# A change to a kernel

A Trainium2 kernel in Tile. Each change is traced through the code before it is run; then its result is given, and at the end why.

## The inputs

From the reference program:

~~~python
D_MODEL = 1024
BATCH = 1
SEQ = 256
DEPTH = 2
CHUNK = 64
HEAD_DIM = 64
N_SELF_HEADS = 12
N_DIFF_HEADS = 6
N_MEM_HEADS = 4
N_MEM = 256
SELF_WIDTH = N_SELF_HEADS * HEAD_DIM
MEM_WIDTH = N_MEM_HEADS * HEAD_DIM
IN_WIDTH = 3 * SELF_WIDTH + MEM_WIDTH
LEFT_CHUNKS = 8
BAND = (LEFT_CHUNKS + 1) * CHUNK
REL_CLIP = 128
N_REL = 2 * REL_CLIP + 1
Q_BLOCK = 128
D_FF = 2816
ROPE_THETA = 10000.0
EPS = 1e-6
NEG_INF = -1e30
N_MIXERS = 2
N_A_LAYERS = (DEPTH + 1) // 2
N_B_LAYERS = DEPTH // 2
DEPTH_2 = 1
N_MIXERS_2 = 3
N_LAYERS_A = len(range(0, DEPTH_2, N_MIXERS_2))
N_LAYERS_B = len(range(1, DEPTH_2, N_MIXERS_2))
N_LAYERS_C = len(range(2, DEPTH_2, N_MIXERS_2))
DEEPNORM_ALPHA = (2.0 * DEPTH_2) ** 0.25
DEEPNORM_BETA = (8.0 * DEPTH_2) ** -0.25
LN_EPS = 1e-5
A_HEADS = 8
A_HEAD_DIM = D_MODEL // A_HEADS
MOBA_BLOCK = 256
MOBA_TOPK = 3
MOBA_Q_CHUNK = 16
REL_BUCKETS = 32
REL_MAX_DIST = 128
B_GROUPS = 8
B_WIDTH = 2 * D_MODEL
B_CHUNK = 128
C_HEADS = 4
C_CHUNK = 64
def setup_inputs(seed=0):
    out = dict(first_inputs(seed))
    for name, value in second_inputs(seed + 1).items():
        if name != "x":
            out[name + "_2"] = value
    return out
def setup_inputs(seed=0):
    import zlib
    import numpy as np
    out = dict(_drawn_inputs(seed))
    spreads = {}
    factors = {'mem_norm': 6.696,
     'mem_q_norm': 8.0,
     'mem_k_norm': 8.0,
     'a_q_norm': 4.641,
     'a_k_norm': 6.18,
     'b_q_norm': 2.953,
     'b_k_norm': 2.827,
     'b_lambda_k1': 2.8,
     'b_lambda_k2': 2.752,
     'b_subln': 3.146,
     'moe_b_router_2': 2.833,
     'moe_b_gate_up_2': 8.0,
     'moe_b_down_2': 8.0}
    for name, (base, spread) in spreads.items():
        noise = np.random.default_rng([zlib.crc32(name.encode()), seed]).standard_normal(out[name].shape)
        drawn = base * np.exp(spread * noise) if base else spread * noise
        out[name] = __import__('jax').numpy.asarray(drawn.astype(out[name].dtype))
    for name, factor in factors.items():
        out[name] = (out[name] * factor).astype(out[name].dtype)
    return out
~~~

## The kernel

This version passes the check below. Parts that the changes do not touch are left out, as marked.

~~~python
import math
from contextlib import ExitStack
import numpy as np
import concourse.bass as bass
import concourse.tile as tile
from concourse import mybir
from concourse.masks import make_identity
F32 = mybir.dt.float32
F32R = mybir.dt.float32r
BF16 = mybir.dt.bfloat16
I32 = mybir.dt.int32
U32 = mybir.dt.uint32
AF = mybir.ActivationFunctionType
ALU = mybir.AluOpType
AX = mybir.AxisListType
PSUM = bass.MemoryType.PSUM
P = 128
D = 1024
KD = D // P
T = 256
NT = T // P
FF = 2816
FG = 256
NFG = FF // FG
RING = 4
RINGS = {"early": 4, "more": 1, "xt": 2, "merge": 2, "ring": RING, "parts": 6, "moe": 2}
NE = 32
LEAD = 2
EG = 2
GATHERED = 4
SLOTS = 64
AWAY = 1000.0
ROOT = (256.0 / 3) ** 2
ALPHA = 2.0 ** 0.25
BEGIN = ("t00 x00 x01 x02 x03 t01 x04 x05 x06 x07 w00 w01 w02 w03 r0 w10 t10 x10 x11 x12 x13 "
         "w11 t11 x14 x15 x16 x17 w12 w13 r1")
ORDER = (
# ... lines 38 to 42 left out
class Net:
    def __init__(self, tc, a):
        self.tc, self.nc, self.a = tc, tc.nc, a
        self.uid = 0
    def setup(self, ctx):
        nc, a = self.nc, self.a
        pool = lambda name, bufs, **kw: ctx.enter_context(self.tc.tile_pool(name=name, bufs=bufs, **kw))
# ... lines 50 to 55 left out
        self.smalls = pool("smalls", 8)
# ... lines 57 to 59 left out
        self.ps_tr = pool("ps_tr", 2, space=PSUM)
# ... lines 61 to 70 left out
    def pool(self, name, bufs, **kw):
        return self.tc.tile_pool(name=self.nm(name), bufs=bufs, reuse_waits="tile", **kw)
    def one(self, shape, name, dt=F32):
        return self.t(self.const, shape, dt, name)
    def mix_consts(self):
        nc, a = self.nc, self.a
        self.hgains = self.one([P, 6], "hgains")
        nc.sync.dma_start(self.hgains, a["h_gain"])
        for i in (0, 1, 4):
            g = self.hgain(i)
            nc.vector.tensor_scalar_mul(g, g, 0.125)
        self.sgain = self.one([P, 1], "sgain")
        nc.sync.dma_start(self.sgain, a["sub_gain"])
        nc.vector.tensor_scalar_mul(self.sgain, self.sgain, 1.0 - (0.8 - 0.6 * math.exp(-0.3)))
    def nm(self, base):
        self.uid += 1
        return f"{base}_{self.uid}"
    def t(self, pool, shape, dt, tag, bufs=None):
        kw = {} if bufs is None else {"bufs": bufs}
        return pool.tile(shape, dt, tag=tag, name=self.nm(tag), **kw)
    def scr(self, cols=512):
        return self.t(self.scratch, [P, 512], F32, "s")[:, :cols]
    def small(self, cols=1, dt=F32):
        return self.t(self.smalls, [P, cols], dt, f"c{cols}", bufs=8)
    def dgain(self, i):
        return self.dgains[:, i * KD:(i + 1) * KD]
    def hgain(self, i):
        return self.hgains[:, i:i + 1]
    def pair(self, pool):
        both = self.t(pool, [P, 2, KD, P], F32R, "w")
        return both[:, 0], both[:, 1]
    def load(self, src, pieces=1):
        raw = self.t(self.ring, [P, 2048], F32, "w")
        n = 2048 // pieces
        for i in range(pieces):
            self.nc.sync.dma_start(raw[:, i * n:(i + 1) * n], src[:, i * n:(i + 1) * n])
        return raw
    def split_steps(self, raw, pool=None):
        pool = pool or self.parts
        hi = self.t(pool, [P, 2048], F32R, "hi")
        lo = self.t(pool, [P, 2048], F32R, "lo")
        shared = self.shared
        def piece(i):
            s = slice(i * 512, (i + 1) * 512)
            self.nc.scalar.activation(hi[:, s], raw[:, s], AF.Copy)
            engine = self.nc.gpsimd if shared and i == 2 else self.nc.vector
            engine.tensor_tensor(lo[:, s], raw[:, s], hi[:, s].bitcast(F32), op=ALU.subtract)
        return (hi, lo), [lambda i=i: piece(i) for i in range(4)]
    def split(self, raw, pool=None):
        parts, steps = self.split_steps(raw, pool)
        for step in steps:
            step()
        return parts
    def unit(self, src, pool=None):
        return self.split(self.load(src), pool)
    def mm3(self, out, lh, ll, rh, rl, start, stop):
        mm = self.nc.tensor.matmul
        mm(out, lh, rh, start=start, stop=False)
        mm(out, lh, rl, start=False, stop=False)
        mm(out, ll, rh, start=False, stop=stop)
    def half_product(self, ps, xT, w, half, js=range(4)):
        hi, lo = xT
        wh, wl = w
        for j in js:
            s = slice(j * 512, (j + 1) * 512)
            self.mm3(ps, hi[:, j], lo[:, j], wh[:, s], wl[:, s], half == j == 0, half == 1 and j == 3)
    def project(self, xT, units):
        ps = self.t(self.ps_mm, [P, 512], F32, "mm")
        for half in range(2):
            self.half_product(ps, [z[:, 4 * half:4 * half + 4] for z in xT], units[half], half)
        return ps
    def rsqrt_steps(self, v, cols=1, tag=None):
        nc = self.nc
        y = self.small(cols) if tag is None else self.t(self.smalls, [P, cols], F32, tag)
        t = self.small(cols)
        def square():
            if cols == 1:
                return [lambda: nc.vector.scalar_tensor_tensor(t, y, v, y, op0=ALU.mult, op1=ALU.mult)]
            return [lambda: nc.vector.tensor_mul(t, y, v), lambda: nc.vector.tensor_mul(t, t, y)]
        step = lambda out, a, c, b, op: lambda: nc.vector.scalar_tensor_tensor(out, a, c, b, op0=op, op1=ALU.mult)
        return y, [lambda: nc.vector.tensor_scalar(y.bitcast(I32), v.bitcast(I32), -0.5, float(0x5F3759DF - (1 << 31)),
                                                   op0=ALU.mult, op1=ALU.add),
                   *square(), step(y, t, 3.0, y, ALU.subtract),
                   *square(), step(t, t, 40.0 / 3, t, ALU.subtract), step(y, t, 80.0, y, ALU.add)]
    def rsqrt(self, v, cols=1, tag=None):
        y, steps = self.rsqrt_steps(v, cols, tag)
        for step in steps:
            step()
        return y
    def rstd(self, x, eps):
        nc = self.nc
        ss = self.small()
        v = self.small()
        junk = self.t(self.scratch, [P, D], BF16, "s")
        nc.scalar.activation(junk, x, AF.Square, accum_out=ss)
        nc.vector.tensor_scalar(v, ss, ROOT / D, ROOT * eps, op0=ALU.mult, op1=ALU.add)
        return self.rsqrt(v, 1, "rs")
    def parts_of(self, ps, hi, lo, gain):
        nc = self.nc
        if gain is None:
            nc.scalar.activation(hi, ps, AF.Copy)
            nc.vector.tensor_sub(lo, ps, hi.bitcast(F32))
            return
        for j in range(ps.shape[1]):
            nc.scalar.activation(hi[:, j], ps[:, j], AF.Copy, scale=gain[:, j:j + 1])
        for j in range(ps.shape[1]):
            nc.vector.scalar_tensor_tensor(lo[:, j], ps[:, j], gain[:, j:j + 1], hi[:, j].bitcast(F32),
                                           op0=ALU.mult, op1=ALU.subtract)
    def transposed(self, src, hi, lo, gain=None):
        for h in range(2):
            self.transposed_half(src, hi, lo, gain, h)
    def transposed_half(self, src, hi, lo, gain, h):
        ps = self.t(self.ps_tr, [P, 4, P], F32, "tr")
        for j in range(4):
            k = 4 * h + j
            self.nc.tensor.transpose(ps[:, j], src[:, k * P:(k + 1) * P], self.ident)
        sl = slice(4 * h, 4 * h + 4)
        self.parts_of(ps, hi[:, sl], lo[:, sl], None if gain is None else gain[:, sl])
# ... lines 189 to 192 left out
        def turn(t, h):
            ps[t, h] = self.t(self.ps_tr, [P, 4, P], F32, "tr")
            for j in range(4):
                k = 4 * h + j
                nc.tensor.transpose(ps[t, h][:, j], self.x[t][:, k * P:(k + 1) * P], self.ident)
        def chunk(t, k):
            hi, lo = (z[:, k] for z in xT[t])
            src, g = ps[t, k // 4][:, k % 4], gain[:, k:k + 1]
            nc.scalar.activation(hi, src, AF.Copy, scale=g)
            nc.vector.scalar_tensor_tensor(lo, src, g, hi.bitcast(F32), op0=ALU.mult, op1=ALU.subtract)
        def rstd(t):
            rs[t] = self.rstd(self.x[t], 1e-6)
# ... lines 205 to 213 left out
    def enter(self, t, gain):
        hi, lo = self.pair(self.xt)
        self.transposed(self.x[t], hi, lo, gain)
        return (hi, lo), None if gain is None else self.rstd(self.x[t], 1e-6)
    def ffn(self, ins, gu, dn, then, hooks={}):
        with self.pool("ffp", 4) as self.ffp, self.pool("dparts", 2) as self.dparts:
            return self.ffn_body(ins, gu, dn, then, hooks)
    def ffn_body(self, ins, gu, dn, then, hooks):
        nc = self.nc
        acc = [[self.t(self.ps_acc, [P, 512], F32, f"acc{t}{h}") for h in range(2)] for t in range(NT)]
        guw, dnw, act, actT = {}, {}, {}, {}
        def gate_up(g, t):
            xT, rs = ins[t]
            ps = self.project(xT, guw[g])
            si, av = self.scr(FG), self.scr(FG)
            nc.scalar.activation(si, ps[:, :FG], AF.Silu, scale=rs)
            nc.vector.scalar_tensor_tensor(av, ps[:, FG:], rs, si, op0=ALU.mult, op1=ALU.mult)
            act[g, t] = av
        def turn(g, t, pool=None):
            ps = self.t(self.ps_tr, [P, 4, P], F32, "tr")
            for j in range(2):
                nc.tensor.transpose(ps[:, j], act[g, t][:, j * P:(j + 1) * P], self.ident)
            if pool is None:
                hi, lo = (self.t(self.ffp, [P, 2, P], F32R, "a" + p) for p in "hl")
            else:
                both = self.t(pool, [P, 2, 2, P], F32R, "s")
                hi, lo = both[:, 0], both[:, 1]
            self.parts_of(ps[:, :2], hi, lo, None)
            actT[g, t] = hi, lo
        def down(g, t):
            hi, lo = actT[g, t]
            wh, wl = dnw[g]
            for h in range(2):
                for j in range(2):
                    s = slice(j * D + h * 512, j * D + (h + 1) * 512)
                    self.mm3(acc[t][h], hi[:, j], lo[:, j], wh[:, s], wl[:, s],
                             g == 0 and j == 0, g == NFG - 1 and j == 1)
        def leave(t):
            for h in range(2):
                xs = self.x[t][:, h * 512:(h + 1) * 512]
                nc.vector.scalar_tensor_tensor(xs, acc[t][h], 0.5, xs, op0=ALU.mult, op1=ALU.add)
# ... lines 255 to 283 left out
        def second():
            down(last, 1)
            leave(1)
            return then(1)
        return [first, second]
    def head_norm(self, raw, heads, dh, eps=1e-6, pool=False):
        nc = self.nc
        sq = self.scr(heads * dh).rearrange("p (h d) -> p h d", h=heads)
        nc.gpsimd.tensor_tensor(sq, raw, raw, op=ALU.mult)
        v = self.small(heads)
        nc.vector.tensor_reduce(v, sq, axis=AX.X, op=ALU.add)
        nc.vector.tensor_scalar(v, v, ROOT / dh, ROOT * eps, op0=ALU.mult, op1=ALU.add)
        r = self.rsqrt(v, heads)
        engine = nc.gpsimd if pool else nc.vector
        engine.tensor_tensor(raw, raw, r.unsqueeze(2).to_broadcast([P, heads, dh]), op=ALU.mult)
    def turn_heads(self, raw, n, outs):
        nc = self.nc
        ps = self.t(self.ps_tr, [P, 4, P], F32, "tr")
        for j in range(n):
            nc.tensor.transpose(ps[:, j], raw[:, j * P:(j + 1) * P], self.ident)
        for first, count, dest, scale in outs:
            nc.scalar.activation(dest, ps[:, first:first + count], AF.Copy, scale=scale)
    def scores(self, qT, kT, nk, dh):
        nc = self.nc
        sc = [self.t(self.ps_acc, [P, 2, 256], F32, f"acc0{s}") for s in range(2)]
        for p in range(2):
            for s in range(2):
                if dh == 64:
                    q, k = (z[s * 64:(s + 1) * 64, p] for z in (qT, kT))
                else:
                    q, k = qT[:, 2 * p + s], kT[:, 2 * p + s]
                nc.tensor.matmul(sc[s][:, p, :nk], q, k, start=True, stop=True)
        return sc
# ... lines 317 to 343 left out
    def turn_blocks(self, blocks, dest, vector):
        nc = self.nc
        ps = self.t(self.ps_tr, [P, 4, P], F32, "tr")
        for i, b in enumerate(blocks):
            nc.tensor.transpose(ps[:, i], b, self.ident)
        src = ps[:, :len(blocks)]
        if len(dest.shape) == 4:
            src = src.rearrange("p (a b) q -> p a b q", a=dest.shape[1])
        if vector:
            nc.vector.tensor_copy(dest, src)
        else:
            nc.scalar.activation(dest, src, AF.Copy)
    def turn_causal(self, e, t, heads, pT):
        for b in range(t + 1):
            self.turn_blocks([e[:, h, b * P:(b + 1) * P] for h in range(heads)], pT[:, :, t + b], b == 0)
    def weigh(self, pT, v, dh, o_hi, o_lo):
        nc = self.nc
        per = P // dh
# ... lines 362 to 372 left out
    def mem_enter(self, l):
        self.mem = []
        for t in range(NT):
            m = self.t(self.ffp, [P, D], F32, "mem", bufs=1)
            self.nc.sync.dma_start(m, self.a["mem"][t * P:(t + 1) * P])
            hi, lo = (self.t(self.ffp, [P, KD, P], F32R, f"mem{p}", bufs=2) for p in "hl")
            self.transposed(m, hi, lo, self.dgain(4 + l))
            self.mem.append(((hi, lo), self.rstd(m, 1e-6)))
# ... lines 381 to 407 left out
    def rope_tables(self):
        nc, a = self.nc, self.a
        S = self.scr
# ... lines 411 to 462 left out
    def merge_into(self, oT, w_out):
        self.oT, self.mps, self.mw, self.mu = oT, {}, w_out, {}
# ... lines 465 to 476 left out
    def mixer(self, l, ins, then):
        with self.pool("mix", 1) as self.mix, self.pool("att", 2) as self.att:
            return self.mixer_body(l, ins, then)
    def mixer_body(self, l, ins, then):
# ... lines 481 to 487 left out
        qT, kT, bias, pT, sums, w, raws, probs, outs = ({} for _ in range(9))
        w_in = a["w_in"][l]
        chunks = {0: 0, "m": 2, 1: 4, 2: 6}
        def dest(c):
            return [z[:, chunks[c]:chunks[c] + 2] for z in oT]
        def pj_mem_v(t):
            if t == 0:
                w["m"] = [self.unit(w_in[3, h]) for h in range(2)]
            xT, rs = ins[t]
            ps = self.project(xT, w["m"])
            raw = raws["m", t] = self.scr(256)
            nc.scalar.activation(raw, ps[:, :256], AF.Copy, scale=rs)
            nc.scalar.activation(v[:, t, :256], ps[:, 256:], AF.Copy, scale=rs)
            self.head_norm(raw.rearrange("p (h d) -> p h d", h=4), 4, 64)
        def pj_v(t):
            if t == 0:
                w["v"] = [self.unit(w_in[4, h]) for h in range(2)]
            xT, rs = ins[t]
            ps = self.project(xT, w["v"])
            nc.scalar.activation(v[:, t, 256:], ps, AF.Copy, scale=rs)
# ... lines 508 to 520 left out
        def turn(c, t):
            sl = slice(t * P, (t + 1) * P)
            if c == "m":
                self.turn_heads(raws[c, t], 2, [(0, 2, qmT[:, :, sl], self.hgain(l))])
                return
            if t == 0:
                qT[c] = self.t(self.mix, [P, 2, T], F32, "qT", bufs=2)
                kT[c] = self.t(self.mix, [P, 2, T], F32, "kT", bufs=2)
            gq, gk = (1.0, 1.0) if diff else (self.hgain(4), self.hgain(5))
            self.turn_heads(raws[c, t], 4, [(0, 2, qT[c][:, :, sl], gq), (2, 2, kT[c][:, :, sl], gk)])
# ... lines 531 to 589 left out
        def turn_out(c):
            ps = self.t(self.ps_tr, [P, 4, P], F32, "tr")
            for i in range(4):
                nc.tensor.transpose(ps[:, 2 * (i % 2) + i // 2], outs[c][:, i * P:(i + 1) * P], self.ident)
            ps = ps.rearrange("p (h t) q -> p h (t q)", t=NT)
            hi, lo = dest(c)
            nc.scalar.activation(hi, ps, AF.Copy, scale=self.sgain)
            nc.vector.scalar_tensor_tensor(lo, ps, self.sgain, hi.bitcast(F32), op0=ALU.mult, op1=ALU.subtract)
        def out_mem():
            ps = self.t(self.ps_acc, [P, 2, 256], F32, f"acc1{self.pv}")
            self.pv = 1 - self.pv
            for p in range(2):
                for s in range(2):
                    for b in range(2):
                        h = 2 * p + s
                        nc.tensor.matmul(ps[64 * s:64 * s + 64, p], self.vm[:, b, h * 64:(h + 1) * 64],
                                         pT["m"][p][:, s, b], start=b == 0, stop=b == 1)
            self.parts_of(ps, *dest("m"), None)
        def product(h, t):
            self.merge(h, t, range(4))
        def chunk(h, t, c):
            self.merge(h, t, (2 * c + 2, 2 * c + 3))
            if c == 2:
                xs = self.x[t][:, h * 512:(h + 1) * 512]
                nc.vector.tensor_add(xs, xs, self.mps[t, h])
        def enter(t):
            left.append(then(0) if t == 0 else lambda: then(1))
        def alone():
            self.shared = False
        left = []
# ... lines 620 to 688 left out
        def turn(c, t):
            g = c // 2
            sl = slice(t * P, (t + 1) * P)
            hs = slice(c % 2 * 2, c % 2 * 2 + 2)
            self.turn_heads(raws[c, t], 4, [(0, 2, qT[g][:, hs, sl], P ** -0.5), (2, 2, kT[g][:, hs, sl], 1.0)])
        def pj_v(c, t):
            if t == 0:
                w["v", c] = [self.unit(a["w_in2"][4 + c, h]) for h in range(2)]
            ps = self.project(ins[t][0], w["v", c])
            nc.scalar.activation(v[:, t, c * 512:(c + 1) * 512], ps, AF.Copy)
        def attend(c, t):
            nk = (t + 1) * P
            sc = self.scores(qT[c][:, :, t * P:(t + 1) * P], kT[c][:, :, :nk], nk, 128)
            probs[c, t], _ = self.softmax(sc, nk, lambda h: bias[c][h // 2][:, h % 2, 256 - nk:])
        def flip(c, t):
            if t == 0:
                pT[c] = self.t(self.att, [P, 4, 3, P], F32, "pT")
            self.turn_causal(probs[c, t], t, 4, pT[c])
        def out(c):
            both = self.t(self.keep, [P, 2, 4, T], F32R, "qk" if c else "oT")
            oT.append([both[:, 0], both[:, 1]])
            self.weigh(pT[c], lambda h, b: v[:, b, c * 512 + h * 128:c * 512 + (h + 1) * 128], 128, *oT[c])
# ... lines 711 to 739 left out
        def late():
            flip(1, 1)
            out(1)
        return late
    def moe_consts(self):
# ... lines 745 to 749 left out
        both = self.scr(2 * KD * NE).rearrange("p (i k n) -> p i k n", i=2, k=KD)
        b_r, rows = self.scr(NE), self.scr(2 * NE).rearrange("p (i n) -> p i n", i=2)
# ... lines 752 to 775 left out
        self.before = self.one([P, P], "before", BF16)
        nc.gpsimd.affine_select(self.before, self.ones, pattern=[[1, P]], compare_op=ALU.is_gt, fill=0.0,
                                base=0, channel_multiplier=-1)
    def land(self):
        nc = self.nc
        x = self.x
        half = [slice(h * 512, (h + 1) * 512) for h in range(2)]
        st = [self.t(self.smalls, [P, 2, 6], F32, "st", bufs=2) for t in range(NT)]
        mv = [self.t(self.smalls, [P, 2], F32, "mv", bufs=2) for t in range(NT)]
        less = [self.t(self.smalls, [P, 1], F32, "less", bufs=2) for t in range(NT)]
        r, steps, lg = {}, {}, {}
        def add(t, h):
            xs = x[t][:, half[h]]
            nc.vector.scalar_tensor_tensor(xs, xs, ALPHA, self.mps[t, h], op0=ALU.mult, op1=ALU.add)
            nc.vector.bn_stats(st[t][:, h], xs)
        def stats(t):
            nc.vector.bn_aggr(mv[t], st[t])
            v = self.small()
            nc.vector.tensor_scalar(v, mv[t][:, 1:2], ROOT, ROOT * 1e-5, op0=ALU.mult, op1=ALU.add)
            nc.vector.tensor_scalar_mul(less[t], mv[t][:, :1], -1.0)
            r[t], steps[t] = self.rsqrt_steps(v, 1, "rs")
        def step(t, n):
            for _ in range(n):
                steps[t].pop(0)()
        def norm(t, h):
            xs = x[t][:, half[h]]
            nc.vector.tensor_scalar(xs, xs, less[t], r[t], op0=ALU.add, op1=ALU.mult)
        def turned(t):
            xT = []
            for h in range(2):
                ps = self.t(self.ps_tr, [P, 4, P], F32, "tr")
                for j in range(4):
                    k = 4 * h + j
                    nc.tensor.transpose(ps[:, j], x[t][:, k * P:(k + 1) * P], self.ident)
                xh = self.scr().rearrange("p (k q) -> p k q", k=4)
                nc.scalar.activation(xh, ps, AF.Copy)
                xT.append(xh)
            return xT
        def product(t, xT):
            lg[t] = ps = self.t(self.ps_acc, [P, 4, P], F32, f"acc1{t}")
            for k in range(KD):
                nc.tensor.matmul(ps[:, 0, :NE], xT[k // 4][:, k % 4], self.w_r[:, k], start=k == 0, stop=k == KD - 1)
        with self.tc.manual_schedule(engines={mybir.EngineType.DVE, mybir.EngineType.Activation}):
# ... lines 819 to 834 left out
            step(1, len(steps[1]))
            route = [self.route(t, lg[t], less[t], r[t]) for t in range(NT)]
            def go(t, n):
                for _ in range(n):
                    next(route[t], None)
# ... lines 840 to 847 left out
            go(0, 1)
            hot = [self.one_hot(0, slice(0, EG))]
            banks = self.gather_banks()
            for k in range(GATHERED):
                if k == 2:
                    go(1, 5)
                self.gather_tile(0, k, hot[0], banks[k // 2][:, k % 2], k % 2 == 0, False)
            hot.append(self.one_hot(1, slice(0, EG)))
        return hot, banks
    def route(self, t, ps, less, r):
        nc = self.nc
        lg = self.one([P, NE], f"logit{t}")
        nc.vector.scalar_tensor_tensor(lg, self.gain_r, less, ps[:, 0, :NE], op0=ALU.mult, op1=ALU.add)
        yield
        nc.vector.scalar_tensor_tensor(lg, lg, r, self.bias_r, op0=ALU.mult, op1=ALU.add)
        yield
        top = self.one([P, 8], f"top{t}")
        ix = self.small(8, U32)
        ixf = self.small(8)
        nc.vector.max(top, lg)
        yield
        nc.vector.max_index(ix, top, lg)
        yield
        nc.vector.tensor_copy(ixf, ix)
        sel = self.small(NE)
        yield
        nc.vector.tensor_scalar(sel, self.ids, ixf[:, 0:1], None, op0=ALU.is_equal)
        for j in range(1, 3):
            yield
            nc.vector.scalar_tensor_tensor(sel, self.ids, ixf[:, j:j + 1], sel, op0=ALU.is_equal, op1=ALU.add)
        ch = self.one([P, NE], f"ch{t}", BF16)
        yield
        nc.vector.scalar_tensor_tensor(ch, self.ids, ixf[:, 3:4], sel, op0=ALU.is_equal, op1=ALU.add)
        self.chosen.append(ch)
        yield
        for u in range(t):
            nc.tensor.matmul(ps[:, 1, :NE], self.ones, self.chosen[u], start=u == 0, stop=False)
        nc.tensor.matmul(ps[:, 1, :NE], self.before, ch, start=t == 0, stop=True)
        pos = self.one([P, NE], f"pos{t}")
# ... lines 887 to 902 left out
    def plan_rest(self):
        nc = self.nc
        ps = self.t(self.ps_tr, [P, 4, P], F32, "tr")
        for t in range(NT):
            nc.tensor.matmul(ps[:, 0, :NE], self.ones, self.chosen[t], start=t == 0, stop=t == NT - 1)
        cnt = self.small(NE)
        nb = self.small(NE)
        nc.vector.tensor_copy(cnt, ps[:, 0, :NE])
        nc.vector.tensor_scalar(nb, cnt, float(SLOTS), None, op0=ALU.is_gt)
        for r in range(2, T // SLOTS):
            nc.vector.scalar_tensor_tensor(nb, cnt, float(r * SLOTS), nb, op0=ALU.is_gt, op1=ALU.add)
        end = self.t(self.moep, [P, NE], F32, "rest_end")
        first = self.t(self.moep, [P, NE], F32, "rest_first")
        nc.vector.tensor_copy(end, nb)
        step = 1
        while step < NE:
            old = self.small(NE)
            nc.vector.tensor_copy(old, end)
            nc.vector.tensor_add(end[:, step:], old[:, step:], old[:, :NE - step])
            step *= 2
        nc.vector.tensor_sub(first, end, nb)
        total = self.t(self.moep, [P, 1], I32, "rest_total")
        nc.vector.tensor_copy(total, end[:, NE - 1:])
        return [total, first, end]
    def rest(self, n, first, end, pick, spare, acc, ln):
        nc, a = self.nc, self.a
        turn = self.t(self.moep, [P, 1], F32, "turn")
        nc.vector.memset(turn, 0.0)
        with self.tc.For_i(0, n, 1):
            here, late = self.small(NE), self.small(NE)
            junk = self.small(NE)
            nc.vector.tensor_scalar(here, end, turn, None, op0=ALU.is_gt)
            nc.vector.tensor_scalar(late, first, turn, None, op0=ALU.is_gt)
            nc.vector.tensor_sub(here, here, late)
            def at(v, start=0.0):
                r = self.small()
                nc.vector.tensor_tensor_reduce(junk, v, here, 1.0, start, ALU.mult, ALU.add, r)
                return r
            ef = at(self.ids)
            ei = self.small(1, I32)
            nc.vector.tensor_copy(ei, ef)
            base = at(first)
            nc.vector.tensor_sub(base, turn, base)
            nc.vector.tensor_scalar(base, base, 1.0, float(SLOTS), op0=ALU.add, op1=ALU.mult)
            nc.vector.tensor_scalar_add(turn, turn, 1.0)
            pos, gate = [], []
            for t in range(NT):
                p = at(self.pos[t])
                nc.vector.tensor_sub(p, p, base)
                pos.append(p)
                gate.append(at(self.gates[t]))
            pk = self.t(self.smalls, [P, 2], F32, "pkr")
            for h in range(2):
                nc.vector.tensor_copy(pk[:, h:h + 1], at(pick[:, :, h]))
            hot = [self.one_hot_of(t, pos[t]) for t in range(NT)]
            xg = self.scr().rearrange("p (k s) -> p k s", k=KD)
            self.gather(hot, xg)
            gT = self.back(self.gated(hot, gate, 1), 1)
            e = nc.sync.value_load(ei[:1, :1], min_val=0, max_val=NE - 1)
            gu, dn = a["w_gu"][bass.ds(e, 1)], a["w_dn"][bass.ds(e, 1)]
            def load(i, src):
                nc.sync.dma_start(spare[i % 2], src)
                return spare[i % 2]
            banks = self.gate_up_banks(pk)
            for k in range(KD):
                self.gate_up(banks[0], xg[:, k], load(k, gu[0, k * P:(k + 1) * P]), k)
            y = self.down(self.turn_act(self.gated_unit(*banks)),
                          lambda i: load(i, dn[0, i * 256:(i + 1) * 256].rearrange("(c p) d -> p c d", c=2)))
            for h in range(2):
                hs = slice(64 * h, 64 * h + 64)
                for t in range(NT):
                    so_far = self.scr()
                    nc.vector.tensor_copy(so_far, acc[t][h])
                    nc.tensor.matmul(acc[t][h], self.ident, so_far, start=True, stop=False)
                    nc.tensor.matmul(acc[t][h], gT[t][hs, 0], y[hs], start=False, stop=True)
            self.finish(acc, ln)
    def bias_rows(self):
        nc = self.nc
        self.brow = rows = self.one([P, 2, 512], "brow", F32R)
        for gu in range(2):
            raw = self.scr()
            nc.gpsimd.dma_start(raw, self.a["b_gu"][:, gu])
            hi = self.t(self.scratch, [P, 512], F32R, "s")
            nc.vector.tensor_copy(hi, raw)
            for h in range(2):
                a, b = slice(64 * h, 64 * h + 32), slice(64 * h + 32, 64 * h + 64)
                nc.vector.tensor_copy(rows[a, gu], raw[a])
                nc.vector.tensor_sub(rows[b, gu], raw[b], hi[b].bitcast(F32))
        self.pick = pick = self.one([P, NE, 2], "pick")
        nc.gpsimd.memset(pick, 0.0)
        for i in range(4):
            s = slice(32 * i, 32 * i + 32)
            nc.gpsimd.tensor_copy(pick[s, :, i // 2], self.ident[s, s])
    def gather_banks(self):
        return [self.t(pool, [P, 2, 256], F32, tag)[:, :, :EG * SLOTS] for pool, tag in
                ((self.ps_acc, "acc00"), (self.ps_acc, "acc01"), (self.ps_tr, "tr"), (self.ps_tr, "tr"))]
    def gather_tile(self, t, k, hot, out, start, stop):
        self.nc.tensor.matmul(out, self.x[t][:, k * P:(k + 1) * P], hot, start=start, stop=stop)
    def gathered(self, k2, ps, xg):
        n = xg.shape[-1]
        for j in range(2):
            k = 2 * k2 + j
            g, b = (self.ln1[:, i:i + 1] for i in (k, KD + k))
            if j:
                self.nc.scalar.activation(xg[:, k], ps[:, j, :n], AF.Identity, scale=g, bias=b)
            else:
                self.nc.vector.tensor_scalar(xg[:, k], ps[:, j, :n], g, b, op0=ALU.mult, op1=ALU.add)
    def gather(self, hot, xg):
        n = xg.shape[-1]
        for k2 in range(KD // 2):
            ps = self.t(self.ps_tr, [P, 2, 256], F32, "tr")
            for j in range(2):
                for t in range(NT):
                    self.gather_tile(t, 2 * k2 + j, hot[t], ps[:, j, :n], t == 0, t == NT - 1)
            self.gathered(k2, ps, xg)
    def one_hot(self, t, es):
        return self.one_hot_of(t, self.pos[t][:, es])
    def one_hot_of(self, t, pos):
        n = pos.shape[-1]
        shape = [P, n, SLOTS]
        oh = self.scr(n * SLOTS)
        self.nc.vector.tensor_tensor(oh.rearrange("p (e s) -> p e s", e=n),
                                     self.slots.unsqueeze(1).to_broadcast(shape),
                                     pos.unsqueeze(2).to_broadcast(shape), op=ALU.is_equal)
        return oh
    def gated(self, hot, gate, n):
        out = []
        for t in range(NT):
            g = self.scr(n * 2 * SLOTS).rearrange("p (e c s) -> p e c s", e=n, c=2)
            for c in range(2):
                self.nc.vector.tensor_mul(g[:, :, c], hot[t].rearrange("p (e s) -> p e s", e=n),
                                          gate[t].unsqueeze(2).to_broadcast([P, n, SLOTS]))
            out.append(g)
        return out
    def back(self, gated, n):
        nc = self.nc
        out = []
        for t in range(NT):
            ps = self.t(self.ps_tr, [P, 4, P], F32, "tr")
            for e in range(n):
                nc.tensor.transpose(ps[:, e], gated[t][:, e].rearrange("p c s -> p (c s)"), self.ident)
            gT = self.t(self.moep, [P, n, P], F32, f"back{t}") if n > 1 else self.scr(P).unsqueeze(1)
            nc.scalar.activation(gT, ps[:, :n], AF.Copy, scale=1.0 / 1.702)
            out.append(gT)
        return out
    def expert_units(self):
        a = self.a
        gu = lambda e, ks: (a["w_gu"][e, k * P:(k + 1) * P] for k in ks)
        yield from gu(0, range(LEAD))
        for e in range(NE):
            yield from gu(e, range(LEAD, KD))
            if e + 1 < NE:
                yield from gu(e + 1, range(LEAD))
            for i in range(4):
                yield a["w_dn"][e, i * 256:(i + 1) * 256].rearrange("(c p) d -> p c d", c=2)
    def fetch(self, src=None):
        i = self.loads % sum(RINGS.values())
        self.loads += 1
        for name, n in RINGS.items():
            if i < n:
                break
            i -= n
        tag = "w" if name != "parts" else ("hi", "lo")[i % 2]
        raw = self.t(self.rings[name], [P, 2048], F32, tag)
        if self.loads == NE * 12:
            for c in range(2):
                self.nc.sync.dma_start(raw[:, c * D:(c + 1) * D], src[:, c])
        elif src is not None:
            self.nc.sync.dma_start(raw, src)
        return raw
    def prefetch(self, name, n=None):
        if name not in self.rings:
            self.rings[name] = self.ctx.enter_context(self.pool(name, RINGS[name], side="right"))
        self.ahead += [self.fetch(next(self.units)) for _ in range(n or RINGS[name])]
    def unit_of_expert(self):
        return self.ahead.pop(0) if self.ahead else self.fetch(next(self.units))
    def gate_up_banks(self, pick):
        nc = self.nc
        ps = [self.t(self.ps_mm, [P, 512], F32, "mm") for _ in range(2)]
        pk = self.t(self.scratch, [P, 512], F32R, "s")[:, :2 * SLOTS].rearrange("p (h s) -> p h s", h=2)
        nc.gpsimd.tensor_copy(pk, pick.unsqueeze(2).to_broadcast([P, 2, SLOTS]))
        return ps, pk.rearrange("p h s -> p (h s)")
    def gate_up(self, ps, xk, w, k):
        for gu in range(2):
            for h in range(2):
                c = gu * D + h * 512
                self.nc.tensor.matmul(ps[gu][64 * h:64 * h + 64], xk, w[:, c:c + 512], start=k == 0, stop=False)
    def gated_unit(self, ps, pk):
        nc = self.nc
        for gu in range(2):
            nc.tensor.matmul(ps[gu], pk, self.brow[:, gu], start=False, stop=True)
        g, u = self.scr(), self.scr()
        nc.vector.tensor_scalar_min(g, ps[0], 7.0)
        nc.scalar.activation(g, g, AF.Silu, scale=1.702)
        nc.vector.tensor_scalar(u, ps[1], 7.0, -7.0, op0=ALU.min, op1=ALU.max)
        nc.vector.scalar_tensor_tensor(u, u, 1.0, g, op0=ALU.add, op1=ALU.mult)
        return u
    def turn_act(self, u):
        nc = self.nc
        pt = self.t(self.ps_tr, [P, 4, P], F32, "tr")
        for j in range(4):
            nc.tensor.transpose(pt[:, j], u[:, j * P:(j + 1) * P], self.ident)
        aT = self.scr().rearrange("p (j s) -> p j s", j=4)
        nc.scalar.activation(aT, pt, AF.Copy)
        return aT
    def down(self, aT, unit):
        nc = self.nc
        py = self.t(self.ps_tr, [P, 512], F32, "tr")
        for i in range(4):
            w = unit(i)
            for c in range(2):
                h, j = i // 2, i % 2 * 2 + c
                for d in range(2):
                    nc.tensor.matmul(py[64 * d:64 * d + 64], aT[:, j, 64 * h:64 * h + 64],
                                     w[:, c * D + d * 512:c * D + d * 512 + 512],
                                     start=i == 0 and c == 0, stop=i == 3 and c == 1)
        y = self.scr()
        nc.vector.tensor_copy(y, py)
        return y
    def moe(self):
        with self.pool("moe", RINGS["moe"]) as self.rings["moe"], self.pool("moep", 1) as self.moep:
            self.moe_body()
    def down_bias(self, acc):
        nc = self.nc
        bd = [self.t(self.scratch, [NE, 512], F32, "s") for h in range(2)]
        for h in range(2):
            nc.gpsimd.dma_start(bd[h], self.a["b_dn"][:, h * 512:(h + 1) * 512])
        for t in range(NT):
            ps = self.t(self.ps_tr, [P, 4, P], F32, "tr")
            nc.tensor.transpose(ps[:NE, 0], self.gates[t], self.ident)
            gT = self.scr(P)[:NE]
            nc.vector.tensor_copy(gT, ps[:NE, 0])
            for h in range(2):
                nc.tensor.matmul(acc[t][h], gT, bd[h], start=False, stop=False)
    def moe_body(self):
        nc, a = self.nc, self.a
        hot, banks = self.land()
        acc = [[None, None], [None, None]]
        group, bank, back = {}, {}, {}
        def start(e):
            bank[e] = self.gate_up_banks(self.pick[:, e])
            if e % EG == 0:
                es = slice(e, e + EG)
                xg = self.t(self.moep, [P, KD, EG * SLOTS], F32, "xg")
                group[e // EG] = xg, [self.one_hot(t, es) for t in range(NT)] if e else hot
                if e:
                    self.gather(group[e // EG][1], xg)
        def product(e, k):
            xg, hot = group[e // EG]
            if e == 0 and k % 2 == 0:
                for j in range(2):
                    for t in range(0 if k >= GATHERED else 1, NT):
                        self.gather_tile(t, k + j, hot[t], banks[k // 2][:, j], t == j == 0, t == j == 1)
                self.gathered(k // 2, banks[k // 2], xg)
            j = e % EG
            self.gate_up(bank[e][0], xg[:, k, j * SLOTS:(j + 1) * SLOTS], self.unit_of_expert(), k)
        def weights(e):
            if e == 0:
                for t in range(NT):
                    self.gate(t)
            es = slice(e, e + EG)
            back[e // EG] = self.back(self.gated(group[e // EG][1], [g[:, es] for g in self.gates], EG), EG)
        def residual(t):
            tiles = []
            for h in range(2):
                ps = self.t(self.ps_tr, [P, 4, P], F32, "tr")
                xT = self.scr().rearrange("p (k q) -> p k q", k=4)
                for j in range(4):
                    k = 4 * h + j
                    nc.tensor.transpose(ps[:, j], self.x[t][:, k * P:(k + 1) * P], self.ident)
                    g, b = (self.ln1_alpha[:, i:i + 1] for i in (k, KD + k))
                    nc.vector.tensor_scalar(xT[:, j], ps[:, j], g, b, op0=ALU.mult, op1=ALU.add)
                tiles.append(xT)
            return tiles
        def add_residual(t, tiles):
            for h in range(2):
                for j in range(4):
                    nc.tensor.matmul(acc[t][h][:, j * P:(j + 1) * P], tiles[h][:, j], self.ident, start=False, stop=False)
        def combine(e, y):
            gT = back[e // EG]
            for t in range(NT):
                for h in range(2):
                    hs = slice(64 * h, 64 * h + 64)
                    if e == 0:
                        acc[t][h] = self.t(self.ps_acc, [P, 512], F32, f"acc{t}{h}")
                    nc.tensor.matmul(acc[t][h], gT[t][hs, e % EG], y[hs], start=e == 0, stop=e == NE - 1)
        start(0)
        for k in range(LEAD):
            product(0, k)
        for e in range(NE):
            for k in range(LEAD, KD):
                product(e, k)
                if e and k == LEAD:
                    combine(e - 1, y)
                    if e == 1:
                        self.down_bias(acc)
                    if e == NE // 2:
                        add_residual(0, residual(0))
                    if e == NE - 1:
                        last = residual(1)
            if e == 2:
                plan = self.plan_rest()
            if e == 5:
                plan[0] = nc.values_load(plan[0][:1, :1], min_val=0, max_val=T * 4 // SLOTS)
            if e == NE - 1:
                break
            u = self.gated_unit(*bank[e])
            if e % EG == 0:
                weights(e)
            start(e + 1)
            product(e + 1, 0)
            aT = self.turn_act(u)
            for k in range(1, LEAD):
                product(e + 1, k)
            y = self.down(aT, lambda i: self.unit_of_expert())
        with self.tc.manual_schedule(engines={mybir.EngineType.PE}):
            u = self.gated_unit(*bank[e])
            add_residual(1, last)
            y = self.down(self.turn_act(u), lambda i: self.unit_of_expert())
        spare = [self.fetch() for _ in range(2)]
        ln = self.fetch(a["ln2"])
        combine(NE - 1, y)
        self.finish(acc, ln)
        self.rest(*plan, self.pick, spare, acc, ln)
    def finish(self, acc, ln):
        nc = self.nc
        less, r, steps, z = {}, {}, {}, {}
        half = [slice(h * 512, (h + 1) * 512) for h in range(2)]
        g, b = ln[:, :D], ln[:, D:]
        def stats(t):
            st = self.t(self.smalls, [P, 2, 6], F32, "st", bufs=2)
            for h in range(2):
                nc.vector.bn_stats(st[:, h], acc[t][h])
            mv = self.t(self.smalls, [P, 2], F32, "mv", bufs=2)
            nc.vector.bn_aggr(mv, st)
            v = self.small()
            less[t] = self.t(self.smalls, [P, 1], F32, "less", bufs=2)
            nc.vector.tensor_scalar(v, mv[:, 1:2], ROOT, ROOT * 1e-5, op0=ALU.mult, op1=ALU.add)
            nc.vector.tensor_scalar_mul(less[t], mv[:, :1], -1.0)
            r[t], steps[t] = self.rsqrt_steps(v)
        def centre(t, h):
            z[t, h] = self.scr()
            if t and h:
                nc.vector.scalar_tensor_tensor(z[t, h], acc[t][h], less[t], g[:, half[h]], op0=ALU.add, op1=ALU.mult)
            else:
                nc.scalar.activation(z[t, h], acc[t][h], AF.Identity, bias=less[t])
                nc.gpsimd.tensor_tensor(z[t, h], z[t, h], g[:, half[h]], op=ALU.mult)
        def scale(t, h):
            nc.vector.scalar_tensor_tensor(z[t, h], z[t, h], r[t], b[:, half[h]], op0=ALU.mult, op1=ALU.add)
            nc.sync.dma_start(self.out[t * P:(t + 1) * P, half[h]], z[t, h])
        with self.tc.manual_schedule(engines={mybir.EngineType.DVE}):
            stats(0)
            centre(0, 0)
            centre(0, 1)
            stats(1)
            centre(1, 0)
            for pair in zip(steps[0], steps[1]):
                for step in pair:
                    step()
            scale(0, 0)
            centre(1, 1)
            scale(0, 1)
            scale(1, 0)
            scale(1, 1)
def halves(w):
    K, N = w.shape
    return w.reshape(K // 512, 4, P, N // 512, 512).transpose(3, 0, 2, 1, 4).reshape(N // 512, K // 512, P, 2048)
def gate_up_units(g, u):
    both = np.stack([g.reshape(D, NFG, FG), u.reshape(D, NFG, FG)], 2)
    return halves(both.reshape(D, NFG * 512))
def down_units(w):
    return w.reshape(NFG, 2, P, D).transpose(0, 2, 1, 3).reshape(NFG, P, 2048)
def rows(v):
    return np.broadcast_to(np.asarray(v).reshape(1, -1), (P, np.asarray(v).size))
def buckets(rel):
    n = np.maximum(rel, 0)
    large = 16 + (np.log(np.maximum(n, 1) / 16) / math.log(8) * 16).astype(np.int32)
    return np.where(n < 16, n, np.minimum(large, 31))
def layout(z):
    z = {k: np.asarray(v) for k, v in z.items()}
    o = {"x": z["x"][0], "mem": z["mem"][0], "pos": z["positions"].reshape(NT, P).T}
    o["freq"] = rows(1.0 / np.float32(10000.0) ** (np.arange(0, 64, 2, dtype=np.float32) / np.float32(64)))
    cols = lambda v: v.reshape(KD, P).T
    o["d_gain"] = np.concatenate([cols(z[n][l]) for n in ("ffn1_norm", "mix_norm", "mem_norm", "ffn2_norm")
                                  for l in range(2)], 1)
    hg = [z["mem_q_norm"][0], z["mem_q_norm"][1], z["mem_k_norm"][0], z["mem_k_norm"][1],
          z["a_q_norm"][0], z["a_k_norm"][0]]
    o["h_gain"] = np.stack([np.concatenate([v, v]) for v in hg], 1)
    o["sub_gain"] = z["b_subln"].reshape(P, 1)
    o["b_gain"] = rows(np.concatenate([z["b_q_norm"][0], z["b_k_norm"][0]]))
    o["lam"] = rows(np.concatenate([z["b_lambda_" + n][0] for n in ("q1", "k1", "q2", "k2")]))
    for i in "12":
        o["gu" + i] = np.stack([gate_up_units(z[f"ffn{i}_w_gate"][l], z[f"ffn{i}_w_up"][l]) for l in range(2)])
# ... lines 1296 to 1299 left out
    w = z["w_in"]
    q, k, v, qm = (w[:, :, s] for s in (slice(0, 768), slice(768, 1536), slice(1536, 2304), slice(2304, 2560)))
    w = np.concatenate([np.concatenate([q[:, :, c * 256:(c + 1) * 256], k[:, :, c * 256:(c + 1) * 256]], 2)
                        for c in range(3)] + [qm, v], 2)
# ... lines 1304 to 1311 left out
    o["m_bias"] = z["rel_bias_2"].T[:, buckets(rel)].transpose(1, 0, 2).reshape(P, 2, 4, 256)
    o["ln2"] = rows(np.concatenate([z["ln_g_2"][0, 1], z["ln_b_2"][0, 1]]))
    o["ln1_cols"] = np.concatenate([cols(z["ln_g_2"][0, 0]), cols(z["ln_b_2"][0, 0])], 1)
    o["w_r"] = z["moe_w_router_2"][0].reshape(KD, P, NE).transpose(1, 0, 2)
    o["b_r"] = rows(z["moe_b_router_2"][0])
    bg = z["moe_b_gate_up_2"][0].reshape(NE, 2, 2, 512).transpose(2, 0, 1, 3)
    o["b_gu"] = np.stack([bg, bg], 1).reshape(P, 2, 512)
    o["b_dn"] = z["moe_b_down_2"][0]
    o["w_gu"] = z["moe_w_gate_up_2"][0]
    o["w_dn"] = z["moe_w_down_2"][0]
    return {k: np.ascontiguousarray(v) for k, v in o.items()}
def build(tc, a, out):
    net = Net(tc, a)
    with ExitStack() as ctx:
        net.ctx, net.out = ctx, out
        net.setup(ctx)
        net.dense()
        net.moe()
def kernel(**inputs):
    import concourse.bacc as bacc
    from concourse.bass_utils import run_bass_kernel_spmd
    arrays = layout(inputs)
    nc = bacc.Bacc("TRN2", target_bir_lowering=False, num_devices=1)
    aps = {n: nc.dram_tensor(n, v.shape, mybir.dt.from_np(v.dtype), kind="ExternalInput").ap()
           for n, v in arrays.items()}
    out = nc.dram_tensor("out", (T, D), F32, kind="ExternalOutput").ap()
    with tile.TileContext(nc) as tc:
        build(tc, aps, out)
    r = run_bass_kernel_spmd(nc, [arrays], core_ids=[0])
    return r.results[0]["out"].reshape(1, T, D)
~~~

## The check

Each version is built for the chip and then run in the instruction-level simulator with its race detector on. The run must end, and the outputs must be finite and agree with the reference within bounds. A version can fail by a data race, a semaphore race, a deadlock, NaN or inf, wrong values, a read of memory that it has not written, or a refusal by the build. The simulator fills memory that was never written with NaN and refuses most reads of bytes that still belong to an earlier tile. Tile gives a tile its slot at its first write; tiles of one tag take their slots in the order in which the code first writes them, while other ready work may be reordered; a deadlock over slots is found when the kernel is built.

## Change 1, to the kernel above

~~~diff
--- before.py
+++ after.py
@@ -975,7 +975,7 @@
                     nc.vector.tensor_copy(so_far, acc[t][h])
                     nc.tensor.matmul(acc[t][h], self.ident, so_far, start=True, stop=False)
                     nc.tensor.matmul(acc[t][h], gT[t][hs, 0], y[hs], start=False, stop=True)
-            self.finish(acc, ln)
+            self.finish(acc, [ln])
     def bias_rows(self):
         nc = self.nc
         self.brow = rows = self.one([P, 2, 512], "brow", F32R)
@@ -1054,7 +1054,11 @@
             if e + 1 < NE:
                 yield from gu(e + 1, range(LEAD))
             for i in range(4):
-                yield a["w_dn"][e, i * 256:(i + 1) * 256].rearrange("(c p) d -> p c d", c=2)
+                if e + 1 < NE:
+                    yield a["w_dn"][e, i * 256:(i + 1) * 256].rearrange("(c p) d -> p c d", c=2)
+                else:
+                    rows, cols = (slice(j * 512, (j + 1) * 512) for j in (i % 2, i // 2))
+                    yield a["w_dn"][e, rows, cols].rearrange("(c p) d -> p c d", c=4)
     def fetch(self, src=None):
         i = self.loads % sum(RINGS.values())
         self.loads += 1
@@ -1066,7 +1070,7 @@
         raw = self.t(self.rings[name], [P, 2048], F32, tag)
         if self.loads == NE * 12:
             for c in range(2):
-                self.nc.sync.dma_start(raw[:, c * D:(c + 1) * D], src[:, c])
+                self.nc.sync.dma_start(raw[:, c * D:(c + 1) * D], src[:, 2 * c:2 * c + 2])
         elif src is not None:
             self.nc.sync.dma_start(raw, src)
         return raw
@@ -1117,6 +1121,19 @@
                                      w[:, c * D + d * 512:c * D + d * 512 + 512],
                                      start=i == 0 and c == 0, stop=i == 3 and c == 1)
         y = self.scr()
+        nc.vector.tensor_copy(y, py)
+        return y
+    def down_half(self, aT, h, unit):
+        nc = self.nc
+        py = self.t(self.ps_tr, [P, 512], F32, "tr")[:, :256]
+        for r in range(2):
+            w = unit()
+            for j in range(4):
+                for q in range(2):
+                    nc.tensor.matmul(py[64 * q:64 * q + 64], aT[:, j, 64 * r:64 * r + 64],
+                                     w[:, j * 512 + q * 256:j * 512 + (q + 1) * 256],
+                                     start=r == j == 0, stop=r == 1 and j == 3)
+        y = self.scr(256)
         nc.vector.tensor_copy(y, py)
         return y
     def moe(self):
@@ -1185,7 +1202,7 @@
                     hs = slice(64 * h, 64 * h + 64)
                     if e == 0:
                         acc[t][h] = self.t(self.ps_acc, [P, 512], F32, f"acc{t}{h}")
-                    nc.tensor.matmul(acc[t][h], gT[t][hs, e % EG], y[hs], start=e == 0, stop=e == NE - 1)
+                    nc.tensor.matmul(acc[t][h], gT[t][hs, e % EG], y[hs], start=e == 0, stop=False)
         start(0)
         for k in range(LEAD):
             product(0, k)
@@ -1218,23 +1235,31 @@
         with self.tc.manual_schedule(engines={mybir.EngineType.PE}):
             u = self.gated_unit(*bank[e])
             add_residual(1, last)
-            y = self.down(self.turn_act(u), lambda i: self.unit_of_expert())
-        spare = [self.fetch() for _ in range(2)]
-        ln = self.fetch(a["ln2"])
-        combine(NE - 1, y)
-        self.finish(acc, ln)
+            aT = self.turn_act(u)
+            def half(h):
+                y, gT = self.down_half(aT, h, self.unit_of_expert), back[e // EG]
+                for t in range(NT):
+                    for q in range(2):
+                        s = slice(64 * q, 64 * q + 64)
+                        nc.tensor.matmul(acc[t][h][:, q * 256:(q + 1) * 256], gT[t][s, e % EG], y[s],
+                                         start=False, stop=q == 1)
+            half(0)
+            rows = []
+            def others():
+                half(1)
+                rows.extend(self.fetch(src) for src in (None, None, a["ln2"]))
+            self.finish(acc, rows, others)
+        *spare, ln = rows
         self.rest(*plan, self.pick, spare, acc, ln)
-    def finish(self, acc, ln):
+    def finish(self, acc, rows, others=lambda: None):
         nc = self.nc
         less, r, steps, z = {}, {}, {}, {}
         half = [slice(h * 512, (h + 1) * 512) for h in range(2)]
-        g, b = ln[:, :D], ln[:, D:]
+        st = [self.t(self.smalls, [P, 2, 6], F32, "st", bufs=2) for t in range(NT)]
         def stats(t):
-            st = self.t(self.smalls, [P, 2, 6], F32, "st", bufs=2)
-            for h in range(2):
-                nc.vector.bn_stats(st[:, h], acc[t][h])
+            nc.vector.bn_stats(st[t][:, 1], acc[t][1])
             mv = self.t(self.smalls, [P, 2], F32, "mv", bufs=2)
-            nc.vector.bn_aggr(mv, st)
+            nc.vector.bn_aggr(mv, st[t])
             v = self.small()
             less[t] = self.t(self.smalls, [P, 1], F32, "less", bufs=2)
             nc.vector.tensor_scalar(v, mv[:, 1:2], ROOT, ROOT * 1e-5, op0=ALU.mult, op1=ALU.add)
@@ -1243,14 +1268,19 @@
         def centre(t, h):
             z[t, h] = self.scr()
             if t and h:
-                nc.vector.scalar_tensor_tensor(z[t, h], acc[t][h], less[t], g[:, half[h]], op0=ALU.add, op1=ALU.mult)
+                nc.vector.scalar_tensor_tensor(z[t, h], acc[t][h], less[t], rows[-1][:, half[h]],
+                                               op0=ALU.add, op1=ALU.mult)
             else:
                 nc.scalar.activation(z[t, h], acc[t][h], AF.Identity, bias=less[t])
-                nc.gpsimd.tensor_tensor(z[t, h], z[t, h], g[:, half[h]], op=ALU.mult)
+                nc.gpsimd.tensor_tensor(z[t, h], z[t, h], rows[-1][:, half[h]], op=ALU.mult)
         def scale(t, h):
-            nc.vector.scalar_tensor_tensor(z[t, h], z[t, h], r[t], b[:, half[h]], op0=ALU.mult, op1=ALU.add)
+            b = rows[-1][:, D + h * 512:D + (h + 1) * 512]
+            nc.vector.scalar_tensor_tensor(z[t, h], z[t, h], r[t], b, op0=ALU.mult, op1=ALU.add)
             nc.sync.dma_start(self.out[t * P:(t + 1) * P, half[h]], z[t, h])
         with self.tc.manual_schedule(engines={mybir.EngineType.DVE}):
+            for t in range(NT):
+                nc.vector.bn_stats(st[t][:, 0], acc[t][0])
+            others()
             stats(0)
             centre(0, 0)
             centre(0, 1)
~~~

### Trace

1. The diff, hunk by hunk.
- `rest`: passes `[ln]` to `finish`.
- `expert_units`: the four down units of expert 31 become [512 rows × 512 columns] blocks, shaped [128, 4, 512].
- `fetch`: load 384 takes `src[:, 2c:2c+2]`.
- New `down_half`: PSUM tag "tr" cut to 256 columns, 16 matmuls, one scratch tile `y`.
- `combine`: `stop=False` always.
- End of `moe_body`: `half(0)`, then `finish` inside the PE `manual_schedule`. The calls `half(1)` and three `fetch` move into `others`, and `combine(NE - 1, y)` is removed.
- `finish`: both "st" tiles are declared up front, `bn_stats` of half 0 is hoisted, and `others()` runs inside the DVE `manual_schedule`. Gain and bias come from `rows[-1]`.

2. Do the units arrive in the order `down_half` expects? `rows` follows `i % 2` and `cols` follows `i // 2`.
- i=0: rows 0:512, cols 0:512.
- i=1: rows 512:1024, cols 0:512.
- i=2: rows 0:512, cols 512:1024.
- i=3: rows 512:1024, cols 512:1024.
`half(0)` draws i=0,1 as r=0,1, and `half(1)` draws i=2,3. Partition p, chunk j of unit r holds row r·512 + j·128 + p.

3. Does `aT` match those rows? In the old `down`, unit i, chunk c held row i·256 + c·128 + p, with h = i//2 and j = i%2·2 + c. That equals h·512 + j·128 + p, multiplied by `aT[:, j, 64 * h:64 * h + 64]`. The new line uses `aT[:, j, 64 * r:64 * r + 64]` against row r·512 + j·128 + p, so the pairing is unchanged. The last slice, j=3 and q=1, is 1792:2048 and ends at the edge of the tile.

4. Load count and DMA shapes. Each expert yields 8 + 4 units, so load 384 = `NE * 12` is still i=3 of expert 31. Each of its two DMAs writes [128, 1024] from a source [128, 2, 512], which is 1024 elements per partition in order j = 2c, 2c+1. Loads 381 to 383 write [128, 2048] from [128, 4, 512]. Contiguous runs are 512 fp32 = 2 KiB, four per partition, far below any descriptor limit. Loads 385, 386 and 387 are spare, spare and `ln2`, in the old order, so the ring positions are the same. `*spare, ln = rows` unpacks them accordingly.

5. Accumulation in `py`. `start=r == j == 0` is true for q=0 and q=1 at r=0, j=0. q=0 writes partitions 0–63 (quadrants 0, 1) and q=1 writes partitions 64–127 (quadrants 2, 3). The Trainium skill, "PSUM — Partial Sum Buffer", says a starting matmul clears the written-bits of the bank only on the quadrants it writes, so q=1 leaves the group of q=0 intact. All these matmuls contract over 128 partitions, which is one row tile. The copy reads only columns 0:256, all written.

6. Values in `half(h)`. `y[64q + s, n]` is slot s, output column h·512 + q·256 + n. `gated` writes both c copies, so `gT[t][0:64]` and `gT[t][64:128]` carry the same weights. The target `acc[t][h][:, q * 256:(q + 1) * 256]` is the right column range. The bits there were set by `combine(0)` with `start=e == 0` over 512 columns, and no later matmul on that bank starts, so both add. `e` is 31 after the `break`, and `back[15]` was made by `weights(30)`. The arithmetic is right, and each bank's group is closed by `stop=q == 1`.

7. Neighbours on TensorE in `half(h)`. With h=0 the four matmuls are:
- t=0, q=0: operands at partitions 0–63, output `acc00` columns 0:256, partitions 0–127.
- t=0, q=1: operands at partitions 64–127, output `acc00` columns 256:512, partitions 0–127.
- t=1, q=0 and t=1, q=1: the same pair into `acc10`.
The Trainium skill, "TensorE: Matmul & The Clock Gate", says the row tile comes from the partition where `lhsT` and `rhs` start, and that matmuls in distinct row groups run concurrently. So q=0 is row tile 0 and q=1 is row tile 64. They are consecutive, and both write one [P, 512] fp32 tile, which is one 2 KiB bank, on all four quadrants.

8. Is that pair ordered? The columns are disjoint, so neither reads or rewrites what the other writes, and no data dependence arises between them. Both operand sets are ready together, since `y` comes from a single `tensor_copy`. Tile gives two TensorE instructions queue order only, and names this as its unguarded case: TensorE writes from different row tiles into one bank need separate PSUM tiles. The Trainium skill, "PSUM — Partial Sum Buffer", says different row tiles cannot access the same bank at once, software must synchronise them, and two such writes into one bank and quadrant raise the collision error. The `manual_schedule` on PE fixes issue order, which keeps the two adjacent, and no printed line adds a wait between them.

9. How did the passing code avoid this? In `combine`, `hs` follows h and so does the bank, so row tile 0 goes to `acc[t][0]` and row tile 64 to `acc[t][1]`. `scores` splits s the same way over `acc00` and `acc01`. The full-row matmuls of `down_bias` and `add_residual` share these banks with 64-row ones, but the new pair is the only printed case of two disjoint 64-row tiles back to back in one bank. The conflict occurs four times, first at h=0, t=0.

10. "st" slots. Two tiles and `bufs=2` fit together. First writes come in the order st[0], st[1]. The "st" tiles of `land` were released after their `bn_aggr`. Both rows of `st[t]` are written before `bn_aggr(mv, st[t])`, row 0 in the hoisted loop and row 1 in `stats`. In `rest`, `others` does nothing and `rows[-1]` is `ln`.

11. Can the fixed orders deadlock? The DVE order is copy y0, `bn_stats(acc00)`, `bn_stats(acc10)`, copy y1, then `stats(0)`. The PE order is `down_half(0)`, its combine, `down_half(1)`, its combine. Each DVE item waits only on PE work earlier in that chain. Tag "tr" has 2 slots, used by pt, py0 and py1, and py1 needs pt released by the ScalarE copy into `aT`, which comes earlier. `rows` is filled by `others()` before the first `centre` reads it. The reads of `acc[t][0]` by DVE overlap PE writes only to "tr" and `acc[t][1]`, which are different banks.

12. Open points. The depth of `scratch` is set in `setup`, which is left out. One `manual_schedule` is now nested in another, and the Trainium skill does not say whether the builder accepts that.

13. Weighing. Layout, loads, flags and slot order close. The nesting is only a possible refusal at build. The pair in step 7 is present on every schedule, at h=0, t=0: row tiles 0 and 64 write bank `acc00` with only queue order between them. The forecast is a PSUM bank conflict, reported as a data race.

Verdict before the run: it fails with a data race (chance of passing: 24 in 100).

### Result

The version failed with a data race.

~~~text
PsumBankConflict: PSUM bank conflict (core 0): PE WRITE(acc00_1810_10449) and the earlier PE WRITE(acc00_1810_10449) both use PSUM bank 0, partitions 0-31, and nothing orders them: the earlier instruction is PE instruction #7266 and engine PE is only synchronized with PE instructions through #7265. PSUM collision: two Tensor Engine matmuls from different row tiles (stationary operands at SBUF partitions 0 and 64, tiling mode 64x128) write the same PSUM bank quadrant (partitions 0-127 and 0-127) without ordering. The PE array runs different row tiles of one tiling mode concurrently; on trn2 this is NRT error 1004 (PSUM_COLLISION) at 4 or more fp32 columns per matmul and silently wrong sums at 1-2 columns.
Prior Instruction I-14318 :  PE Matmult wait:S[DVE_49]>=2034 out=[dt.float32@acc00_1810_10449_set:[[512, 128], [1, 256]]] in=[dt.float32@s_2676_14316_set:[[512, 64], [1, 256]], dt.float32@back0_2643_14153_set+128:[[256, 64], [1, 128]]] start_tensor_calc=False stop_tensor_calc=False tile_size=(64, 128) tile_position=(0, 0) 
Current Instruction I-14319 :  PE Matmult out=[dt.float32@acc00_1810_10449_set+256:[[512, 128], [1, 256]]] in=[dt.float32@s_2676_14316_set+32768:[[512, 64], [1, 256]], dt.float32@back0_2643_14153_set+16512:[[256, 64], [1, 128]]] start_tensor_calc=False stop_tensor_calc=True tile_size=(64, 128) tile_position=(64, 0)  update:S[PE_49]+=2
~~~

## Trying a fix

Steps 7 and 8 found it: I-14318 and I-14319 (#7266 next in queue) are q=0 and q=1 at h=0, t=0, stationary `back0` at partitions 0 and 64, both writing acc00_1810_10449, PSUM bank 0. A repair must order them or make both products one row tile.

~~~diff
--- before.py
+++ after.py
@@ -1134,6 +1134,9 @@
                                      w[:, j * 512 + q * 256:j * 512 + (q + 1) * 256],
                                      start=r == j == 0, stop=r == 1 and j == 3)
-        y = self.scr(256)
-        nc.vector.tensor_copy(y, py)
+        y = self.scr()
+        nc.gpsimd.memset(y, 0.0)
+        for q in range(2):
+            s = slice(64 * q, 64 * q + 64)
+            nc.vector.tensor_copy(y[s, q * 256:(q + 1) * 256], py[s])
         return y
     def moe(self):
@@ -1240,8 +1243,5 @@
                 y, gT = self.down_half(aT, h, self.unit_of_expert), back[e // EG]
                 for t in range(NT):
-                    for q in range(2):
-                        s = slice(64 * q, 64 * q + 64)
-                        nc.tensor.matmul(acc[t][h][:, q * 256:(q + 1) * 256], gT[t][s, e % EG], y[s],
-                                         start=False, stop=q == 1)
+                    nc.tensor.matmul(acc[t][h], gT[t][:, e % EG], y, start=False, stop=True)
             half(0)
             rows = []
~~~

`y` becomes block diagonal: slots times columns 0:256 on partitions 0-63, columns 256:512 on 64-127, zeros elsewhere. `gT[t]` repeats the weights in both halves, so one 128-row matmul per bank gives the same sums and no row-tile pair remains. Each `y` still takes one full scratch slot; the memset is now its first write, ordered before the copies. The remaining risk is a fault in the reordered `finish` that this one hid, or a deadlock there, which looks small. Chance of passing: 86 in 100.

The patched version passed the check.

The pass confirms that one 128-row matmul per bank removes the unordered pair without disturbing the reordered `finish`; it was not run on a chip. This cures the fault. It replaces each pair of 64-row matmuls with one 128-row matmul and adds a memset and a second copy per half. The two repairs named before the patch are not the only ones: two products that write different PSUM banks would not conflict either. The cause's "#7266 next in queue" is wrong: the message gives #7266 to the earlier instruction, I-14318. `combine` and `rest` need no mending.

## Why change 1 failed

The deciding rule is in the Trainium skill, "PSUM — Partial Sum Buffer": different row tiles of one tiling mode must not write one bank and quadrant at once, disjoint columns included, and software must order them. Before the change, `combine` took both `hs` and the bank from h, so its two 64-row tiles went to different banks.

On a chip this would be a fault too: that page gives error 1004 from 4 fp32 columns, and these write 256 (not run on a chip).

The trace in hindsight. Steps 7 and 8 decided it, with the right pair at h=0, t=0.

Three slips, none affecting the outcome:
- Step 6, "no later matmul on that bank starts": `rest` starts on `acc[t][h]`, but after `half`.
- Step 9, "full-row matmuls of `down_bias`": its operands span `NE` = 32 partitions.
- Step 11, "only to "tr" and `acc[t][1]`": `bn_stats` of `acc00` can also overlap the writes to `acc10`, still another bank.

Step 12's doubts rested on the left-out `setup` and on the builder. The failing version was built and ran, so the nested `manual_schedule` is accepted. The patched version keeps that nesting and takes one scratch tile for each `y`, as before, so the depth suffices. The run of the patched version showed no second fault.

To carry over. When a change splits a matmul by operand partition range (such as 0–63 and 64–127), check that pieces of one tiling mode write different PSUM tiles or different quadrants, or have a wait or an explicit drain between them. Disjoint columns of one bank quadrant and TensorE queue order do not separate two row tiles of one tiling mode.
